# A change to a kernel

A Trainium2 kernel in raw Bass. Each change is traced through the code before it is run; then its result is given, and at the end why.

## The inputs

From the reference program:

~~~python
D_MODEL = 1024
BATCH = 1
SEQ = 256
DEPTH = 2
GRID_W = 64
CTX_LEN = 256
GROUP_W = D_MODEL // 4
HEAD_DIM = 64
N_HEADS_GROUP = GROUP_W // HEAD_DIM
SC_KERNEL = 3
MLA_Q_RANK = 256
MLA_KV_RANK = 128
MLA_NOPE = 64
MLA_ROPE = 32
MLA_V = 64
MLA_SCALE = (MLA_NOPE + MLA_ROPE) ** -0.5
Q_BLOCK = 128
CF_KERNEL = 31
NA_ROWS = 8
NA_COLS = 16
NA_SCALE = HEAD_DIM ** -0.5
ROPE_BASE = 10000.0
MLP_HIDDEN = 4 * D_MODEL
N_MOD = 6
EPS = 1e-6
SC_END = 3 * GROUP_W
MLA_Q_END = SC_END + MLA_Q_RANK
MLA_KV_END = MLA_Q_END + MLA_KV_RANK + MLA_ROPE
CF_END = MLA_KV_END + 2 * GROUP_W
NA_Q_END = CF_END + GROUP_W
P_IN = NA_Q_END + 2 * GROUP_W
DEPTH_2 = 1
A_HEADS = 4
A_QK_DIM = 64
A_V_DIM = 2 * A_QK_DIM
A_WIDTH = A_HEADS * A_V_DIM
B_PAIRS = ((128, 1), (512, 4), (2048, 16))
B_GROUPS = len(B_PAIRS)
B_HEADS = 4
B_HEAD_DIM = 128
B_WIDTH = B_HEADS * B_HEAD_DIM
B_BLOCK = 128
A_Q_COLS = A_HEADS * 2 * A_QK_DIM
A_K_COLS = A_HEADS * 2 * A_QK_DIM
A_V_COLS = A_HEADS * A_V_DIM
def setup_inputs(seed=0):
    out = dict(first_inputs(seed))
    for name, value in second_inputs(seed + 1).items():
        if name != "x":
            out[name + "_2"] = value
    return out
def setup_inputs(seed=0):
    import zlib
    import numpy as np
    out = dict(_drawn_inputs(seed))
    spreads = {}
    factors = {'g_q': 8.0,
     'g_kv': 3.326,
     'cf_b_dw': 3.828,
     'cf_ln_b': 5.745,
     'na_rpb': 38.264,
     'conv_b_2': 7.253,
     'cf_ln_g': 2.827}
    for name, (base, spread) in spreads.items():
        noise = np.random.default_rng([zlib.crc32(name.encode()), seed]).standard_normal(out[name].shape)
        drawn = base * np.exp(spread * noise) if base else spread * noise
        out[name] = __import__('jax').numpy.asarray(drawn.astype(out[name].dtype))
    for name, factor in factors.items():
        out[name] = (out[name] * factor).astype(out[name].dtype)
    return out
~~~

## The kernel

This version passes the check below. Parts that the changes do not touch are left out, as marked.

~~~python
import numpy as np
from contextlib import ExitStack
import concourse.bass as bass
from concourse import mybir
D = 1024
SEQ = 256
CTX = 256
NT_ALL = SEQ + CTX
DEPTH = 2
KT = D // 128
GRID = 64
HEADS = 4
# ... lines 13 to 98 left out
        at = ROW_SECTIONS.index((l, sec)) + 1
# ... lines 100 to 140 left out
class At:
    def __init__(self, first, per=0, i=0):
        self.first, self.per, self.i = first, per, i
    def __add__(self, n):
        return At(self.first + n, self.per, self.i)
    def value(self, count):
        if not self.per:
            return count(self.first)
        step = count(self.first + self.per + 2) - count(self.first + 2)
        return self.i * step + (count(self.first + self.per) - step)
    @property
    def slot(self):
        return self.first % SLOTS
    @property
    def pair(self):
        return self.first % 2
HEAD_A = 6
def head_steps(j):
    n = j - HEAD_A
    return [(head, step) for step, at in (("scores", 0), ("transposes", 2), ("values", 3))
            for head in range(HEADS) if n == 4 * head + at]
def causal(qt):
    return 128 * qt, 128 + 128 * qt
A_WIDTH = 384
B_WIDTHS = (384, 768)
OA_SUMS, OA_RSTD = 112, 120
HUGE = 3.0e38
def feature_columns():
    cols, at = {}, 0
    def add(key, n):
        nonlocal at
        cols[key] = at
        at += n
    add("c", 16)
    for l in range(DEPTH):
        for key, n in (("g_pre_mix", 8), ("g_pre_mlp", 8), ("w_sc", 6), ("g_q", 2), ("g_kv", 1),
                       ("cf_w", 62), ("cf_b", 2), ("ln_g", 2), ("ln_b", 2), ("b_mod", 48), ("gpost", 16)):
            add((key, l), n)
    for key, n in (("conv_w2", 132), ("conv_b2", 44), ("head_g2", 1)):
        add(key, n)
    cols["n"] = at
    return cols
FC = feature_columns()
C_IDENT, C_ONES, C_SWAP, C_COS, C_SIN, C_INV, C_EPS, C_ZERO, C_SIGN = 0, 128, 256, 384, 640, 896, 898, 899, 900
C_MEAN = 902
C_N = 960
U_N = 12416
LATENT_STD, LATENT_RSTD = 64, 72
CF_MEAN_VAR, CF_STD, CF_PARTS = 112, 120, 128
f32, f32r, i32 = mybir.dt.float32, mybir.dt.float32r, mybir.dt.int32
ALU, ACT, AX = mybir.AluOpType, mybir.ActivationFunctionType, mybir.AxisListType
SMALL_N = 2 * 384 + 512 + 512
FIRST_LAYER = {"small_in": 16, "bias_in": 16, "latent_sq": 2, "mla_mm": 4, "mla_in": 2, "cf_act": 2, "cf_tanh": 2, "cf_hi": 2, "cf_var": 2, "sc_y": 2, "hidden": 16, "squared": 16}
FIRST_LAYER.update({step: 16 for step in ("scores", "nmax", "exp", "p", "pt_mm", "pt_act", "pt_dve", "o_mm")})
FIRST_LAYER.update({step: 8 for step in ("o_hi", "o_lo")})
FIRST_LAYER.update({"tok_out": 6, "tok_down": 6 * GROUPS1})
HF_PARTS = 4
OCCUPIED, OCCUPIED_FIRST = 2, 3
def first_count(name, t):
    return (2 if name == 'ffn' else 0) + t + 1
def h_count(name, tiles, kt):
    return kt + 1 if name == "mix0" else HF_PARTS * (tiles - 1) + kt // 2 + 1
def step_of(tiles, t, half):
    return t if tiles == 4 else 2 * t + half
def unit_banks(k, c, tiles, t, half):
    if KINDS[c.first] == "out" and t == 0:
        return k.banks(4 + half, 512)
    if KINDS[c.first] == "mix":
        return k.banks(2 * (c + half).pair + t, 512)
    at = c + step_of(tiles, t, half)
    return k.banks(2 * at.pair + (half if tiles == 4 else 0), 512)
def unit_wait(k, eng, c, tiles, t, half, name, l, before=0):
    if t == tiles - 1:
        done = c + 2 + half if KINDS[c.first] == "mix" else c + 2 * half + 1
        eng.wait_ge(k.chunk_mm, done.value(lambda n: n + 1))
    else:
        k.wait(eng, name, l, before + 2 * t + half + 1)
class Core:
    def __init__(self, nc, stack):
        def sb(name, shape, dt=f32, to=stack):
            return to.enter_context(nc.sbuf_tensor(name, shape, dt))
        def sem(name):
            return stack.enter_context(nc.semaphore(name))
        self.nc = nc
        loaded = ExitStack()
        self.w = sb("w", [128, SLOTS, CHUNK], f32, loaded)
        loaded.close()
        self.w_lo = sb("w_lo", [128, SLOTS, CHUNK], f32r)
        self.w_hi = sb("w_hi", [128, SLOTS, CHUNK], f32r)
        self.X = sb("X", [128, 4, D])
        self.Y = sb("Y", [128, 4, D])
        self.h_hi = sb("h_hi", [128, KT * NT_ALL], f32r)
        scratch = ExitStack()
        self.hs = sb("hs", [128, KT * NT_ALL], f32, scratch)
        scratch.close()
        self.h_lo = sb("h_lo", [128, KT * NT_ALL], f32r)
        self.GA = sb("GA", [128, 4, D])
        attention = ExitStack()
        self.U = sb("U", [128, U_N], f32, attention)
        attention.close()
        self.g_hi = sb("g_hi", [128, KT * NT_ALL], f32r)
        self.g_lo = sb("g_lo", [128, KT * NT_ALL], f32r)
        self.R = sb("R", [128, 2, 1024])
        self.hf = sb("hf", [128, 2, 1024])
        sb("U_end", [128, U_N - 2 * KT * NT_ALL - 4096])
        self.SW = sb("SW", [128, SMALL_N])
        self.C = sb("C", [128, C_N])
        self.cond = sb("cond", [128, KT * 32])
        self.mod = sb("mod", [128, DEPTH * 6 * 16])
        self.tiny = sb("tiny", [128, 152])
        self.F = sb("F", [128, FC["n"]])
        self.rows = self.U[:, 10240:10240 + D]
        self.start_rows = self.U[:, 8192:8192 + D]
        self.cft = self.hs[:, 4 * NT_ALL:6 * NT_ALL]
        self.ps = stack.enter_context(nc.psum_tensor("ps", [128, 8, 512], f32))
# ... lines 256 to 269 left out
    def wait(self, eng, name, l, value):
        eng.wait_ge(self.s(name), value + l * FIRST_LAYER.get(name, 1))
    def banks(self, b, n, at=0, parts=slice(0, 128)):
        flat = self.ps[:, :, :].rearrange("p b n -> p (b n)")
        return flat[parts, b * 512 + at:b * 512 + at + n]
    def two(self, c, n, parts=slice(0, 128)):
        return self.ps[parts, 2 * c.pair:2 * c.pair + 2, 0:n]
# ... lines 277 to 283 left out
    def wait(self, n=None):
        self.eng.wait_ge(self.sem, self.base + (self.n if n is None else n))
# ... lines 286 to 294 left out
def feed_hi(k, act, c, halves=(0, 1)):
# ... lines 296 to 298 left out
    for n_half in halves:
        half = slice(n_half * HALF, n_half * HALF + HALF)
        act.activation(k.w_hi[:, c.slot, half], k.w[:, c.slot, half], ACT.Copy).then_inc(k.hi_done, 1)
def feed_lo(k, dve, c, halves=(0, 1)):
    if c.first >= N_CHUNKS or KINDS[c.first] == "mod":
        return
    for n_half in halves:
        half = slice(n_half * HALF, n_half * HALF + HALF)
# ... lines 307 to 309 left out
def sync_program(k, sp, t):
# ... lines 311 to 321 left out
    for n in range(START_CHUNKS):
        sp.dma_start(start_chunk(k, n), t["start"][n]).then_inc(start_in(k, n), 16)
        if n in (3, 5):
            load(At((n - 3) // 2))
    sp.wait_ge(k.s("start_mm"), 1)
    load(At(2))
    load(At(3))
    whole = N_CHUNKS // SLOTS
    with sp.Fori(0, whole - 1) as i:
        for r in range(SLOTS):
            load(At(SLOTS + r, SLOTS, i))
    for n in range(whole * SLOTS, N_CHUNKS):
        load(At(n))
    out = t["out"].rearrange("o (t p) d -> p (o t) d", p=128)
    sp.wait_ge(k.s("res", "ffn"), 1)
    sp.dma_start(out[:, 0, :], k.X[:, 0, :]).then_inc(k.s("out_done"), 16)
    for half in range(2):
        part = slice(half * 512, half * 512 + 512)
        sp.wait_ge(k.s("res", "ffn"), 2 + half)
        sp.dma_start(out[:, 1, part], k.X[:, 1, part]).then_inc(k.s("out_done"), 16)
    sp.wait_ge(k.s("out_done"), 48)
def start_in(k, n):
    return k.w_loaded[(n + 2) % SLOTS] if n < 4 else k.s("start_in", n - 4)
def start_chunk(k, n):
    if n < 2:
        return k.w[:, 2 + n, :]
    if n < 6:
        return k.U[:, (n - 2) * CHUNK:(n - 1) * CHUNK]
    return k.GA[:, 2 * (n - 6):2 * (n - 6) + 2, :].rearrange("p a d -> p (a d)")
def block_buffer(k, n):
    return (k.hf[:, 0, :], k.hf[:, 1, :], k.SW[:, 0:D])[n % BLOCK_BUFFERS]
def block_in(k, n):
    return k.s("block_in", n % BLOCK_BUFFERS)
def rows_in(k):
    return k.s("rows_in")
def condition_rows(k):
    return k.GA[:, 0:2, :]
def mixer_buffers(k):
    U, Yf = k.U, k.Y[:, :, :].rearrange("p t d -> p (t d)")
    b = {}
    for name, at, n in (("bias", 0, 2048), ("pt", 5120, 2048), ("kn", 7168, 1024), ("kr", 8192, 512), ("qn", 8704, 1024),
                        ("qr", 9728, 512), ("sc_in", 10240, 1032), ("cf_acc", 11328, 1024),
                        ("cf_in", 2048, 1144), ("cf_a", 3200, 1024), ("cf_g", 4224, 1024), ("sq", 3200, 1024),
                        ("rope", 3200, 256), ("sc_x", 4224, 1024), ("ckv", 5248, 512), ("cq", 5760, 1024),
                        ("ckv_sq", 6784, 512)):
        b[name] = U[:, at:at + n]
    b["p"] = [U[:, at:at + 1024] for at in (2048, 3072, 4096)]
    b["sc_b"] = Yf[:, 0:1024]
    for name, at in (("na_q", 0), ("na_k", 1024), ("na_v", 2048), ("v", 3072)):
        b[name] = Yf[:, at:at + 1024]
    return b
def attention_units(l):
    stages = [("mla", 0, 512, 2), ("mla", 256, 256, 2), ("na", 0, 512, 6), ("na", 256, 256, 6)]
    return [(kind, pair, qt, q0, nk, kt0) for kind, q0, nk, kt0 in stages if l == 0 or q0 == 0
            for qt in range(2) for pair in range(2)]
def out_feeds(l, units):
    if l == 0:
        return {(units - 4, "middle"): (0, 0), (units - 4, "end"): (0, 1), (units - 3, "middle"): (1, 0),
                (units - 3, "end"): (1, 1)}
    return {}
PASSES = (("hi", "hi"), ("hi", "lo"), ("lo", "hi"))
def chunk_waits(k, pe, c):
    for sem, count in ((k.act_read, ACT_READ_COUNT), (k.dve_read, DVE_READ_COUNT)):
        if c.first >= 2 and count[c.first - 2]:
            pe.wait_ge(sem, c.value(lambda n: count[n - 2]))
def half_wait(k, pe, c, half):
    pe.wait_ge(k.lo_done, c.value(lambda n: 2 * SPLIT_COUNT[n] + half - 1))
def to_features(k, pe, c, h, kts, width, tiles, n, stride, before_kt=None, middle=None, last_first=None):
    chunk_waits(k, pe, c)
    w = {"hi": k.w_hi, "lo": k.w_lo}
    for j in range(tiles):
        for kt in range(kts):
            if j == 0 and kt * width in (0, HALF):
                half_wait(k, pe, c, kt * width // HALF)
            if j == 0 and before_kt:
                before_kt(kt)
            for p, (a, b) in enumerate(PASSES):
                at = kt * width + j * 128
                last = pe.matmul(k.banks(2 * c.pair, n, j * (512 if tiles == 2 else n)), w[a][:, c.slot, at:at + 128],
                                 h[b][:, kt * stride:kt * stride + n],
                                 start=kt == 0 and p == 0, stop=kt == kts - 1 and p == 2)
        if j == 0 and middle:
            middle()
        if j == 0 and last_first:
            last.then_inc(k.s(last_first), 1)
    last.then_inc(k.chunk_mm, 1)
def to_values(k, pe, c, h, n_tiles, stride, middle=None):
    chunk_waits(k, pe, c)
    w = {"hi": k.w_hi, "lo": k.w_lo}
    for t in range(n_tiles):
        for kt in range(KT):
            if t == 0 and kt in (0, 4):
                half_wait(k, pe, c, kt // 4)
            for p, (a, b) in enumerate(PASSES):
                at = kt * stride + t * 128
                last = pe.matmul(k.banks(2 * c.pair, 256, t * (512 if n_tiles == 2 else 256)),
                                 h[a][:, at:at + 128], w[b][:, c.slot, kt * 256:kt * 256 + 256],
                                 start=kt == 0 and p == 0, stop=kt == KT - 1 and p == 2)
        if t == 1 and middle:
            middle()
    last.then_inc(k.chunk_mm, 1)
def to_tokens(k, pe, c, h, kts, tiles, stride, name, late=None, after=None, before={}):
    w = {"hi": k.w_hi, "lo": k.w_lo}
    per = kts // 2
    for t in range(tiles):
        for half in range(2):
            if tiles == 2 or half == 0:
                chunk_waits(k, pe, c + step_of(tiles, t, half))
            for kt in range(kts):
                chunk, local = c + 2 * half + kt // per, kt % per
# ... lines 432 to 474 left out
def halves_of_tokens(k, pe, c, h, name):
    w = {"hi": k.w_hi, "lo": k.w_lo}
    for part in range(2):
        for n in range(2):
# ... lines 479 to 481 left out
            for j in range(2):
                for kt in range(KT):
# ... lines 484 to 487 left out
                    for p, (a, b) in enumerate(PASSES):
                        at, tok = kt * 256 + j * 128, kt * NT_ALL + part * 256
                        last = pe.matmul(k.banks(2 * chunk.pair, 256, j * 512 + part * 256),
# ... lines 491 to 502 left out
        last = pe.transpose(k.banks(4 + 2 * (t % 2), 128, kt * 128), k.Y[:, t, kt * 128:kt * 128 + 128],
                            k.C[:, C_IDENT:C_IDENT + 128])
        if kt in (3, 7):
            last.then_inc(k.s("tp", name), 1)
def first_chunk(k, pe, c, h, name, t):
    w = {"hi": k.w_hi, "lo": k.w_lo}
    stride = NT_ALL if name == "mlp1" else SEQ
    to = k.banks(2 * c.pair, 256, t * 512 + (0 if name == "mix2" else 256))
# ... lines 511 to 517 left out
        at = kt * stride + t * 128
# ... lines 519 to 525 left out
def first_turned(k, pe, c, name, t):
    pe.wait_ge(k.s("first_copy"), first_count(name, t))
    for j in range(2):
        at = t * 256 + j * 128
        last = pe.transpose(k.banks(2 * c.pair, 128, j * 512 + t * 128), k.R[:, 0, at:at + 128],
# ... lines 531 to 533 left out
def last_tile(k, pe, c, h, name):
# ... lines 535 to 539 left out
    else:
        occupied(k, pe, 2 * (1 - c.pair) + (name == "mix2"), OCCUPIED)
# ... lines 542 to 553 left out
        last = pe.transpose(k.banks(4 + kt % 4, 128, t * 128), k.Y[:, t, kt * 128:kt * 128 + 128],
                            k.C[:, C_IDENT:C_IDENT + 128])
# ... lines 556 to 560 left out
def pe_mod_step(k, pe, n, bank):
# ... lines 562 to 564 left out
    if kind == "rows":
        for j in range(2):
            c = At(mod_chunk(l, sec, part) + j)
            pe.wait_ge(k.w_loaded[c.slot], 16 * (c.first // SLOTS + 2))
            for kt in range(KT):
                g = kt % 4
                last = pe.matmul(k.banks(bank, 256, j * 256, slice(32 * g, 32 * g + 32)), k.cond[:, kt * 32:kt * 32 + 32],
# ... lines 572 to 598 left out
        for j in [part] if l == 0 else range(2):
            for kt in range(2):
                at = 1280 + kt * 256 + j * 128
                last = pe.matmul(k.banks(bank, nq, 0 if l == 0 else j * nq), k.SW[:, at:at + 128],
                                 mixer_buffers(k)["cf_acc"][:, kt * nq:kt * nq + nq], start=kt == 0, stop=kt == 1)
        last.then_inc(k.s("mod_mm"), 1)
    else:
        v, half = part // 2, part % 2
        vector_wait(k, pe, l, sec)
        for kt in range(4):
            at = feature(l, sec) + (4 * half + kt) * 2 + v
            last = pe.matmul(k.banks(bank, 128, kt * 128), k.mod[:, at:at + 1].broadcast_to([128, 128]),
                             k.C[:, C_IDENT:C_IDENT + 128], start=True, stop=True)
        last.then_inc(k.s("mod_mm"), 1)
def start_rows(k, pe, n, j, bank):
    _, _, sec, part = MOD_STEPS[n]
    chunk = 4 * part + 2 * sec + j
    if n and j == 0:
        pe.wait_ge(k.s("mod_read"), n)
    pe.wait_ge(start_in(k, chunk), 16)
    for kt in range(KT):
        g = kt % 4
        last = pe.matmul(k.banks(bank, 256, j * 256, slice(32 * g, 32 * g + 32)), k.cond[:, kt * 32:kt * 32 + 32],
                         start_chunk(k, chunk)[:, kt * 256:kt * 256 + 256], start=kt < 4, stop=kt >= 4)
    if j == 1:
        last.then_inc(k.s("start_mm"), 1)
def start_features(k, pe, n, bank):
    part = MOD_STEPS[n][3]
    pe.wait_ge(k.s("mod_read"), n)
    for kt in range(4):
        at = part * 512 + kt * 128
        last = pe.transpose(k.banks(bank, 128, kt * 128), k.start_rows[:, at:at + 128], k.C[:, C_IDENT:C_IDENT + 128])
    last.then_inc(k.s("mod_mm"), 1)
def contraction_half(k, pe, c, h, part, js, ahead=None):
    w = {"hi": k.w_hi, "lo": k.w_lo}
    for j in js:
        for kt in range(4 * part, 4 * part + 4):
            if j == 0 and kt % 4 == 0:
                half_wait(k, pe, c, part)
            if j == 0 and ahead:
                ahead(kt)
            at = kt * 256 + j * 128
            for p, (a, b) in enumerate(PASSES):
                last = pe.matmul(k.banks(2 * c.pair, NT_ALL, j * 512), w[a][:, c.slot, at:at + 128],
                                 h[b][:, kt * NT_ALL:kt * NT_ALL + NT_ALL],
                                 start=kt == 0 and p == 0, stop=kt == KT - 1 and p == 2)
    if part == 1:
        last.then_inc(k.chunk_mm, 1)
def pe_start(k, pe):
    h = {"hi": k.h_hi, "lo": k.h_lo}
    first, second = At(FIRST["win", 0]), At(FIRST["win", 0] + 1)
    def ready(kt):
        pe.wait_ge(k.s("h", "mix0"), h_count("mix0", 4, kt))
        if kt in (2, 3):
            start_rows(k, pe, 4, kt - 2, 3)
    pe.wait_ge(k.s("cond"), 1)
    for j in range(2):
        start_rows(k, pe, 0, j, 3)
    pe.wait_ge(k.s("consts_in"), 16)
    start_features(k, pe, 1, 3)
    for j in range(2):
        start_rows(k, pe, 2, j, 3)
        pe_transposed(k, pe, "mix0", 4, j)
    start_features(k, pe, 3, 3)
    for kt in (2, 3):
        pe_transposed(k, pe, "mix0", 4, kt)
    occupied(k, pe, 2, OCCUPIED_FIRST)
    contraction_half(k, pe, first, h, 0, (0, 1), ready)
    for kt in range(4, 7):
        pe_transposed(k, pe, "mix0", 4, kt)
    start_features(k, pe, 5, 3)
    pe.wait_ge(k.s("hf", "mix0"), 4)
    for j in range(2):
        start_rows(k, pe, 6, j, 7)
    contraction_half(k, pe, second, h, 0, (0,))
    start_features(k, pe, 7, 7)
    contraction_half(k, pe, second, h, 0, (1,))
    pe.wait_ge(k.s("mod_read"), START_STEPS)
    pe_transposed(k, pe, "mix0", 4, 7)
    contraction_half(k, pe, first, h, 1, (0, 1), ready)
    contraction_half(k, pe, second, h, 1, (0, 1))
def pe_mixers(k, pe, l):
    b = mixer_buffers(k)
    nq = NT_ALL if l == 0 else SEQ
    swap, ident = k.C[:, C_SWAP:C_SWAP + 128], k.C[:, C_IDENT:C_IDENT + 128]
    h = {"hi": k.h_hi, "lo": k.h_lo}
    c0 = FIRST["win", l]
    def query(j, to):
        for kt in range(2):
            last = pe.matmul(k.banks(to, nq), k.SW[:, kt * 384 + j * 128:kt * 384 + j * 128 + 128],
                             b["cq"][:, kt * nq:kt * nq + nq], start=kt == 0, stop=kt == 1)
        return last
    def latent_squares():
        k.wait(pe, "latent_sq", l, 2)
        mean_kv, mean_q = (k.C[:, C_MEAN + n:C_MEAN + n + 1].broadcast_to([128, 64]) for n in range(2))
        for t in range(4):
            pe.matmul(k.banks(4, 64, t * 64), b["ckv_sq"][:, t * 128:t * 128 + 128], mean_kv, start=True, stop=True)
        for t in range(nq // 128):
            for kt in range(2):
                last = pe.matmul(k.banks(4, 64, 256 + t * 64), b["sq"][:, kt * nq + t * 128:kt * nq + t * 128 + 128],
                                 mean_q, start=kt == 0, stop=kt == 1)
        last.then_inc(k.s("latent_ssq"), 1)
    def latent_rows():
        k.wait(pe, "latent_rstd", l, 1)
        for bank, first, tiles in ((5, 0, 4), (6, 4, nq // 128)):
            for t in range(tiles):
                at = LATENT_RSTD + first + t
                last = pe.matmul(k.banks(bank, 128, t * 128), k.tiny[:, at:at + 1].broadcast_to([128, 128]), ident,
                                 start=True, stop=True)
        last.then_inc(k.s("latent_bc"), 1)
    def rotary_and_keys():
# ... lines 710 to 712 left out
        query(2, 7).then_inc(k.s("mla_mm"), 1)
        for j in range(2):
            last = pe.matmul(k.banks(5 + j, 512), k.SW[:, 768 + j * 128:768 + j * 128 + 128], b["ckv"],
                             start=True, stop=True)
        last.then_inc(k.s("mla_mm"), 1)
    def queries_and_values():
        k.wait(pe, "qr", l, 1)
        query(0, 7)
        k.wait(pe, "mla_in", l, 1)
        query(1, 4).then_inc(k.s("mla_mm"), 1)
        k.wait(pe, "mla_kv", l, 1)
        for t in range(4):
            last = pe.matmul(k.banks(5, 256, t * 256), b["ckv"][:, t * 128:t * 128 + 128], k.SW[:, 1024:1280],
                             start=True, stop=True)
        last.then_inc(k.s("mla_mm"), 1)
    def rotary_queries():
        k.wait(pe, "mla_q", l, 1)
        pe.matmul(k.banks(7, 256), swap, b["qr"][:, 0:256], start=True, stop=True).then_inc(k.s("swap"), 1)
    units = attention_units(l)
    def scores(i):
        kind, pair, qt, q0, nk, _ = units[i]
        k0 = 0 if nk == 512 else 256
        if i == 0:
            k.wait(pe, "mla_in", l, 2)
        if i >= 2:
            k.wait(pe, "exp", l, i - 1)
        qa, ka = pair * nq + q0 + qt * 128, pair * 512 + k0
        for e in range(2):
            rows = slice(64 * e, 64 * e + 64)
            q, key = (b["qn"], b["kn"]) if kind == "mla" else (b["na_q"], b["na_k"])
            last = pe.matmul(k.banks(4 + 2 * (i % 2) + e, nk), q[rows, qa:qa + 128], key[rows, ka:ka + nk],
                             start=True, stop=kind == "na")
        if kind == "mla":
            for e in range(2):
                rot, q = slice(64 * pair + 32 * e, 64 * pair + 32 * e + 32), q0 + qt * 128
                last = pe.matmul(k.banks(4 + 2 * (i % 2) + e, nk), b["qr"][rot, q:q + 128], b["kr"][rot, k0:k0 + nk],
                                 start=False, stop=True)
        last.then_inc(k.s("scores"), 1)
    def transposes(i):
        nk = units[i][4]
        if i >= 1:
            k.wait(pe, "pt_act", l, i)
            k.wait(pe, "pt_dve", l, i)
        k.wait(pe, "p", l, i + 1)
        for e in range(2):
            for kt in range(nk // 128):
                last = pe.transpose(k.banks(e, 128, kt * 128),
                                    b["p"][i % 3][:, e * nk + kt * 128:e * nk + kt * 128 + 128], ident)
        last.then_inc(k.s("pt_mm"), 1)
    def values(i):
        kind, pair, qt, q0, nk, _ = units[i]
        v = b["v"] if kind == "mla" else b["na_v"]
        t0 = 0 if nk == 512 else 2
        k.wait(pe, "pt_act", l, i + 1)
        k.wait(pe, "pt_dve", l, i + 1)
        if pair == 0 and i >= 2:
            k.wait(pe, "o_lo", l, i // 2)
        for kt in range(nk // 128):
            for e in range(2):
                at = (t0 + kt) * 256 + (2 * pair + e) * 64
                pt = (i % 2) * 1024 + e * 512 + kt * 128
                last = pe.matmul(k.banks(2, 128, pair * 128, slice(64 * e, 64 * e + 64)), v[:, at:at + 64],
                                 b["pt"][:, pt:pt + 128], start=kt == 0, stop=kt == nk // 128 - 1)
        last.then_inc(k.s("o_mm"), 1)
    middle = {4: latent_squares, 9: lambda: scores(1)}
    tokens_ready = {j: lambda kt, tiles=tiles: pe.wait_ge(k.s("h", f"mix{l}"), h_count(f"mix{l}", tiles, kt))
                    for j, tiles in ((0, 2), (2, 4)) if l}
    after = {4: latent_rows, 5: rotary_and_keys, 6: queries_and_values, 7: rotary_queries, 8: lambda: scores(0)}
    for j, kind in enumerate(WIN):
        n = NT_ALL if kind in WIN_ALL_TOKENS else nq
        if l == 0 and j < 2:
            continue
        if kind == "nv":
            to_values(k, pe, At(c0 + j), h, 4, NT_ALL, middle.get(j))
        else:
            to_features(k, pe, At(c0 + j), h, KT, 256, 2, n, NT_ALL, before_kt=tokens_ready.get(j), middle=middle.get(j))
        if l == 1 and j == 0:
            pe_tile(k, pe, "mix1", 3)
        if j in after:
            after[j]()
    def fill(i, slot):
        for n in FILL[l][i][slot]:
            pe_mod_step(k, pe, n, 3)
    end = len(units)
    for i in range(end - 2):
        scores(i + 2)
        if i == 0:
            for reads, count in ((k.act_read, ACT_READ_COUNT), (k.dve_read, DVE_READ_COUNT)):
                pe.wait_ge(reads, count[c0 + 9])
        fill(i, 0)
        transposes(i)
        fill(i, 1)
        if i >= 1:
            values(i - 1)
        fill(i, 2)
    transposes(end - 2)
    values(end - 3)
    def mixed(t):
        return lambda: k.wait(pe, "o_lo", l, end // 2 - (4 if l == 0 else 2) + t + 1)
    def convolved():
        pe.wait_ge(k.s("mod_read"), cf_step(l, "cf_pw", CF_HALVES[l] - 1) + 1)
    k.wait(pe, "sc_y", l, 2)
    k.wait(pe, "o_lo", l, 4 if l == 0 else 2)
    tiles = 4 if l == 0 else 2
    before = {(t, 0, 6): mixed(t) for t in range(tiles)}
    before.update({(0, 0, 4): convolved, (0, 1, 0): lambda: transposes(end - 1), (0, 1, 2): lambda: values(end - 2),
                   (0, 1, 4): lambda: values(end - 1)})
    if l == 0:
        before[1, 0, 0] = mixed(3)
    else:
        for n, at in zip(OUT_STEPS, ((0, 0, 5), (0, 1, 3))):
            before[at] = lambda n=n: pe_mod_step(k, pe, n, 3)
    to_tokens(k, pe, At(FIRST["out", l]), h, KT, tiles, NT_ALL, "tok_out", after=f"mlp{l}", before=before)
def pe_mlp(k, pe, l):
    tiles = 4 if l == 0 else 2
    n = tiles * 128
    h, g = {"hi": k.h_hi, "lo": k.h_lo}, {"hi": k.g_hi, "lo": k.g_lo}
    c0 = FIRST["mlp", l]
# ... lines 831 to 850 left out
def pe_second(k, pe):
# ... lines 852 to 855 left out
    def step_a(hd, step):
        if step == "scores":
# ... lines 858 to 861 left out
            for qt in range(2):
                at, width = causal(qt)
                for cmp in range(2):
                    rows = slice(64 * cmp, 64 * cmp + 64)
# ... lines 866 to 984 left out
    for name, at, n in (("qa", 0, 1024), ("ka", 1024, 1024), ("va", 2048, 1024), ("qb", 3072, 3072),
                        ("kb", 6144, 3072), ("vb", 9216, 3072), ("gate", 0, 3072), ("z", 4096, 2048),
                        ("zb", 6144, 2048)):
        b[name] = k.U[:, at:at + n]
    for name, at, n in (("pa", 0, 4 * A_WIDTH), ("oa_sq", 1536, 256), ("pta", 2048, 2 * A_WIDTH), ("pb", 0, 1152), ("ptb", 1536, 1152),
                        ("swapped", 3072, 1024), ("gate_end", 3072, 1024)):
# ... lines 991 to 1002 left out
def col(k, at, n=1):
    return k.F[:, at:at + n]
def mod_col(of, l, sec, kt, v):
    at = feature(l, sec) + kt * 2 + v
# ... lines 1007 to 1019 left out
        last = act.activation(k.hf[:, kt % 2, part * 256:part * 256 + 256], k.banks(4 + kt % 4, 256, part * 256),
                              ACT.Identity, bias=shift(kt, part), scale=gain(kt, part))
# ... lines 1022 to 1028 left out
def act_mod_step(k, act, n, bank):
# ... lines 1030 to 1048 left out
    elif kind == "cf_pw":
        nq = 256 * CF_HALVES[l]
        act.wait_ge(k.s("mod_mm"), mod_mm_count(n + 1))
        hk = k.h_hi[:, :].rearrange("p (k n) -> p k n", k=KT)
        to = hk[:, 4 + part, :] if l == 0 else hk[:, 4:6, 0:nq]
# ... lines 1054 to 1094 left out
        self.before, self.ga, self.gain, self.shift = before, ga, gain, shift
# ... lines 1096 to 1104 left out
    last = GROUPS1 - 1
# ... lines 1106 to 1124 left out
def act_tail(k, act, o, f):
    eps = k.C[:, C_EPS:C_EPS + 1]
    def squares(t, half):
        at = tail_columns(t)
        part = slice(half * 512, half * 512 + 512)
# ... lines 1130 to 1146 left out
        at = tail_columns(t)
# ... lines 1148 to 1167 left out
    def turn(t):
        act.wait_ge(k.s("first_mm"), first_count(f.to, t))
        act.activation(k.R[:, 0, t * 256:t * 256 + 256], k.banks(2 * f.c.pair, 256, t * 512 + 256),
# ... lines 1171 to 1214 left out
def act_take(k, act, c, out, width, at, func=None, scale=1.0):
    act.wait_ge(k.chunk_mm, c.value(lambda n: n + 1))
    return act.activation(out, k.banks(2 * c.pair, width, at), func or ACT.Copy, scale=scale)
def act_mixers(k, act, o, l):
# ... lines 1219 to 1237 left out
        last = None
# ... lines 1239 to 1241 left out
            act.wait_ge(k.chunk_mm, c.first + 1)
            last = act.activation(b["cf_g"][:, 0:2 * n].rearrange("p (t n) -> p t n", t=2), k.two(c, n), ACT.Sigmoid)
        elif kind == "kv":
            last = act_take(k, act, c, b["kr"], 512, 512)
        elif kind == "q":
            last = act_take(k, act, c, b["cq"][:, 0:n], n, 0)
        elif kind == "nk":
            last = act_take(k, act, c, b["na_k"][:, 0:n], n, 0)
        elif kind == "nq":
            last = act_take(k, act, c, b["na_q"][:, 0:n], n, 0, scale=NA_SCALE)
        elif kind == "nv":
            last = act_take(k, act, c, b["na_v"][:, 0:512], 512, 0)
        if last is not None:
            last.then_inc(k.act_read, 1)
        if kind == "q":
            act.wait_ge(k.dve_read, DVE_READ_COUNT[c0 + 2])
            act.activation(b["ckv_sq"], b["ckv"], ACT.Square).then_inc(k.s("latent_sq"), 1)
            act.wait_ge(k.act_read, ACT_READ_COUNT[c0 + 3])
            act.wait_ge(k.dve_read, DVE_READ_COUNT[c0 + 3])
            act.activation(b["sq"][:, 0:2 * nq], b["cq"][:, 0:2 * nq], ACT.Square).then_inc(k.s("latent_sq"), 1)
            k.wait(act, "latent_ssq", l, 1)
            tiles = 4 + nq // 128
            means = k.banks(4, 512).rearrange("p (t n) -> p t n", n=64)[:, 0:tiles, 0]
            act.activation(k.tiny[:, LATENT_STD:LATENT_STD + tiles], means, ACT.Sqrt,
                           bias=eps).then_inc(k.s("latent_std"), 1)
        elif kind == "sc_c":
            k.wait(act, "mla_mm", l, 2)
            act.activation(b["kn"], k.banks(5, 1024), ACT.Copy).then_inc(k.s("mla_kv"), 1)
        elif kind == "sc_b":
            k.wait(act, "mla_mm", l, 3)
            for part, bank in enumerate((7, 4)):
                last = act.activation(b["qn"][:, part * nq:part * nq + nq], k.banks(bank, nq), ACT.Copy,
                                      scale=MLA_SCALE)
            last.then_inc(k.s("mla_q"), 1)
        elif kind == "nk":
            k.wait(act, "sc_done", l, 1)
        elif kind == "nq":
            k.wait(act, "cf_conv", l, 1)
            exps(0)
            exps(1)
    hk = k.h_hi[:, :].rearrange("p (k n) -> p k n", k=KT)
    act.activation(hk[:, 0:2, 0:nq], b["sc_x"][:, 0:2 * nq].rearrange("p (k n) -> p k n", k=2),
                   ACT.Copy).then_inc(k.s("sc_y"), 1)
    k.wait(act, "sc_y", l, 2)
    def transposed(i):
        nk = units[i][4]
        k.wait(act, "pt_mm", l, i + 1)
        if i >= 2:
            k.wait(act, "o_mm", l, i - 1)
        act.activation(b["pt"][:, (i % 2) * 1024:(i % 2) * 1024 + nk], k.banks(0, nk),
                       ACT.Copy).then_inc(k.s("pt_act"), 1)
    def outputs(i):
        kind, pair, qt, q0, nk, kt0 = units[i]
        k.wait(act, "o_mm", l, i + 1)
        at = q0 + qt * 128
        act.activation(hk[:, kt0:kt0 + 2, at:at + 128], k.banks(2, 256).rearrange("p (k n) -> p k n", k=2),
                       ACT.Copy).then_inc(k.s("o_hi"), 1)
    def fill(i, slot):
        for n in FILL[l][i][slot]:
            act_mod_step(k, act, n, 3)
        if (i, slot) == CF_STATISTICS[l][0]:
            act_cf_statistics(k, act, l)
    end = len(units)
    out = At(FIRST["out", l])
    feeds = out_feeds(l, end)
    def feed(at):
        if at in feeds:
            feed_hi(k, act, out + feeds[at][0], feeds[at][1:])
    for i in range(end - 2):
        fill(i, 0)
        transposed(i)
        feed((i, "middle"))
        fill(i, 1)
        if i >= 1 and units[i - 1][1] == 1:
            outputs(i - 1)
        fill(i, 2)
        exps(i + 2)
        feed((i, "end"))
    transposed(end - 2)
    outputs(end - 3)
    act_feed_rest(k, act, out)
    if l == 1:
        act_mod_step(k, act, OUT_STEPS[0], 3)
    transposed(end - 1)
    if l == 1:
        act_mod_step(k, act, OUT_STEPS[1], 3)
    outputs(end - 1)
def act_mlp(k, act, o, l):
    tiles = 4 if l == 0 else 2
    n = tiles * 128
    vector_wait(k, act, l, 4)
    act_tail(k, act, o, out_tail(k, l))
    if l == DEPTH - 1:
        act.wait_ge(k.s("angles"), 1)
        act.activation(k.GA[:, 3, :], k.GA[:, 3, :], ACT.Sin).then_inc(k.s("tables"), 1)
        act.wait_ge(k.s("lam_sums"), 1)
        act.activation(k.tiny[:, 66:68], k.tiny[:, 64:66], ACT.Exp).then_inc(k.s("lam_exp"), 1)
    c0 = FIRST["mlp", l]
    def group(at, i, first, last):
        for j in range(4):
            c = at(j)
            feed_hi(k, act, c + 2)
            act.wait_ge(k.chunk_mm, c.value(lambda m: m + 1))
            if j >= 2:
                k.wait(act, "hidden", l, i * 4 + (j - 1))
            act.activation(k.R[:, j % 2, 0:2 * n].rearrange("p (t n) -> p t n", t=2), k.two(c, n),
                           ACT.Relu).then_inc(k.act_read, 1)
            act.wait_ge(k.act_read, c.value(lambda m: ACT_READ_COUNT[m]))
            act.activation(k.R[:, j % 2, 0:2 * n], k.R[:, j % 2, 0:2 * n],
                           ACT.Square).then_inc(k.s("squared"), 1)
            if first and j == 0:
                act.wait_ge(rows_in(k), 32)
                act.activation(condition_rows(k), condition_rows(k), ACT.Silu).then_inc(k.s("cond"), 1)
# ... lines 1355 to 1372 left out
def act_second(k, act, o):
# ... lines 1374 to 1420 left out
        at = 2048 + two * 512
# ... lines 1422 to 1450 left out
        at = 3072 + hd * 256
# ... lines 1452 to 1454 left out
    for j in range(4):
        feed_hi(k, act, At(FIRST["mix2"] + j + 2))
        if j >= 2:
            act.wait_ge(k.s("z_f"), j - 1)
            at = slice((j - 2) * 1024, (j - 1) * 1024)
# ... lines 1460 to 1465 left out
    def group(i, g0, steps):
        per = 12 if steps == 4 else 0
        for st in range(steps):
            for kind in range(2):
# ... lines 1470 to 1479 left out
                for t in range(2):
# ... lines 1481 to 1487 left out
                    last = act.activation(k.R[:, st % 2, kind * 512 + t * 256:kind * 512 + t * 256 + 256],
                                          k.banks(2 * c.pair, 256, t * 512), ACT.Identity,
# ... lines 1490 to 1504 left out
def scalar_program(k, act):
# ... lines 1506 to 1508 left out
    act.activation(k.cond[:, :].rearrange("p (k n) -> p k n", n=32)[:, :, 0:2],
                   k.F[:, 0:16].rearrange("p (k n) -> p k n", n=2), ACT.Silu).then_inc(k.s("cond"), 1)
# ... lines 1511 to 1529 left out
def dve_tail(k, dve, o, f):
    def product(t, half):
        part = slice(half * 512, half * 512 + 512)
# ... lines 1533 to 1544 left out
    def residual(t):
        at = tail_columns(t)
# ... lines 1547 to 1549 left out
        for part in (slice(0, 512), slice(512, 1024)) if f.to is None and t else (slice(0, 1024),):
            dve.scalar_tensor_tensor(k.X[:, t, part], k.R[:, t % 2, part], tiny(k, at["rstd1"]), k.X[:, t, part],
                                     ALU.mult, ALU.add).then_inc(k.s("res", f.of), 1)
    def scaled(t, src):
        for part in (slice(0, 512), slice(512, 1024)):
# ... lines 1555 to 1557 left out
        at = tail_columns(t)
# ... lines 1559 to 1572 left out
        at = tail_columns(t)
# ... lines 1574 to 1577 left out
    def features(t, parts):
        for part in parts:
            tok = slice(t * 128, t * 128 + 128)
# ... lines 1581 to 1629 left out
def dve_take(k, dve, c, out, width, at, scale=None):
    dve.wait_ge(k.chunk_mm, c.value(lambda n: n + 1))
    if scale is None:
        return dve.tensor_copy(out, k.banks(2 * c.pair, width, at))
    return dve.tensor_scalar(out, k.banks(2 * c.pair, width, at), scale, None, ALU.mult)
# ... lines 1635 to 1641 left out
        last = dve.tensor_scalar(x, x, k.tiny[:, mean:mean + 1], k.tiny[:, CF_STD + t:CF_STD + t + 1],
                                 ALU.subtract, ALU.mult)
    last.then_inc(k.s("cf_norm"), 1)
def dve_mod_step(k, dve, n, bank, o=None):
# ... lines 1646 to 1660 left out
    elif kind == "cf_pw":
        nq = 256 * CF_HALVES[l]
        hk, lk = (h[:, :].rearrange("p (k n) -> p k n", k=KT) for h in (k.h_hi, k.h_lo))
        at = (slice(None), 4 + part) if l == 0 else (slice(None), slice(4, 6), slice(0, nq))
        src = k.banks(bank, 512) if l == 0 else k.banks(bank, 512).rearrange("p (k n) -> p k n", k=2)
        k.wait(dve, "cf_hi", l, part + 1)
        dve.scalar_tensor_tensor(lk[at], src, 0.5, hk[at].bitcast(f32), ALU.mult,
# ... lines 1668 to 1670 left out
    at = feature(l, sec)
# ... lines 1672 to 1693 left out
        at, step = feature(0, sec) + part * 8, n // 2
# ... lines 1695 to 1718 left out
def dve_mixers(k, dve, o, l):
# ... lines 1720 to 1727 left out
    def zeros():
        dve.wait_ge(k.s("h", f"mix{l}"), h_count(f"mix{l}", 4, KT - 1))
        for ends in (slice(0, 15), slice(271, 286)):
            o.then(dve.memset(cf_in[:, :, 0:seg, ends], 0.0))
        for ends in (slice(0, 1), slice(257, 258)):
# ... lines 1733 to 1801 left out
    def maxima(i):
        kind, pair, qt, q0, nk, _ = units[i]
        k.wait(dve, "scores", l, i + 1)
        sc2 = k.ps[:, 4 + 2 * (i % 2):6 + 2 * (i % 2), :]
        if kind == "na" and q0 == 0:
            k.wait(dve, "bias_in", l, 16)
            bias = b["bias"].rearrange("p (h q n) -> p h q n", h=HEADS, q=2)[:, 2 * pair:2 * pair + 2, qt, :]
# ... lines 1809 to 1819 left out
        last.then_inc(k.s("p"), 1)
    for j, kind in enumerate(WIN):
        c = At(c0 + j)
        if l == 0 or j:
            feed_lo(k, dve, c + 2)
        n = NT_ALL if kind in WIN_ALL_TOKENS else nq
        if kind in ("cf_a", "sc_x", "sc_b"):
            dve_take(k, dve, c, b[kind][:, n:2 * n], n, 512).then_inc(k.dve_read, 1)
            if l == 1 and j == 0:
                feed_lo(k, dve, c + 2)
                zeros()
        elif kind == "cf_g":
            dve.wait_ge(k.act_read, ACT_READ_COUNT[c.first])
            dve.wait_ge(k.dve_read, DVE_READ_COUNT[c.first - 1])
            o.link(dve.tensor_tensor(cf_in[:, :, 0:seg, 15:271],
                                     b["cf_a"][:, 0:2 * n].rearrange("p (k s n) -> p k s n", k=2, s=seg),
                                     b["cf_g"][:, 0:2 * n].rearrange("p (k s n) -> p k s n", k=2, s=seg), ALU.mult))
        elif kind == "kv":
            dve_take(k, dve, c, b["ckv"], 512, 0).then_inc(k.dve_read, 1)
        elif kind == "q":
            dve_take(k, dve, c, b["cq"][:, n:2 * n], n, 512).then_inc(k.dve_read, 1)
        elif kind == "nk":
            dve_take(k, dve, c, b["na_k"][:, n:2 * n], n, 512).then_inc(k.dve_read, 1)
        elif kind == "nq":
            dve_take(k, dve, c, b["na_q"][:, n:2 * n], n, 512, NA_SCALE).then_inc(k.dve_read, 1)
        elif kind == "nv":
            dve_take(k, dve, c, b["na_v"][:, 512:1024], 512, 512).then_inc(k.dve_read, 1)
        elif kind == "sc_c":
            dve.wait_ge(k.chunk_mm, c.first + 1)
            dve.wait_ge(k.act_read, ACT_READ_COUNT[c.first])
            dve.wait_ge(k.dve_read, DVE_READ_COUNT[c.first - 1])
            dve.tensor_tensor(sc_in[:, :, 0:seg, 1:257],
                              k.two(c, n).rearrange("p k (s n) -> p k s n", s=seg), scx,
                              ALU.mult).then_inc(k.dve_read, 1)
        between(kind)
        conv_taps(TAPS[l][j] - (TAPS_FIRST if kind == "q" else 0))
        if kind == "nq":
            maxima(0)
            maxima(1)
            probabilities(0)
    hk, lk = (h[:, :].rearrange("p (k n) -> p k n", k=KT) for h in (k.h_hi, k.h_lo))
    k.wait(dve, "sc_y", l, 1)
    dve.tensor_tensor(lk[:, 0:2, 0:nq], b["sc_x"][:, 0:2 * nq].rearrange("p (k n) -> p k n", k=2),
                      hk[:, 0:2, 0:nq].bitcast(f32), ALU.subtract).then_inc(k.s("sc_y"), 1)
    def transposed(i):
        nk = units[i][4]
        k.wait(dve, "pt_mm", l, i + 1)
        if i >= 2:
            k.wait(dve, "o_mm", l, i - 1)
        at = (i % 2) * 1024 + 512
        dve.tensor_copy(b["pt"][:, at:at + nk], k.banks(1, nk)).then_inc(k.s("pt_dve"), 1)
    def outputs(i):
        kind, pair, qt, q0, nk, kt0 = units[i]
        k.wait(dve, "o_hi", l, i // 2 + 1)
        at = q0 + qt * 128
        dve.tensor_tensor(lk[:, kt0:kt0 + 2, at:at + 128], k.banks(2, 256).rearrange("p (k n) -> p k n", k=2),
                          hk[:, kt0:kt0 + 2, at:at + 128].bitcast(f32), ALU.subtract).then_inc(k.s("o_lo"), 1)
    def fill(i, slot):
        for n in FILL[l][i][slot]:
            dve_mod_step(k, dve, n, 3, o)
        if (i, slot) == CF_STATISTICS[l][1]:
            dve_cf_norm(k, dve, o, l)
    end = len(units)
    out = At(FIRST["out", l])
    feeds = out_feeds(l, end)
    def feed(at):
        if at in feeds:
            feed_lo(k, dve, out + feeds[at][0], feeds[at][1:])
    for i in range(end - 2):
        maxima(i + 2)
        if i >= 2 and units[i - 2][1] == 1:
            outputs(i - 2)
        fill(i, 0)
        probabilities(i + 1)
        transposed(i)
        feed((i, "middle"))
        fill(i, 1)
        fill(i, 2)
        feed((i, "end"))
    probabilities(end - 1)
    transposed(end - 2)
    outputs(end - 3)
    dve_feed_rest(k, dve, out)
    transposed(end - 1)
    outputs(end - 1)
def row_block(k, dve, o, n):
    l, sec, kt = ROW_BLOCKS[n]
    dve.wait_ge(block_in(k, n), 16 * (n // BLOCK_BUFFERS + 1))
    if n == 0:
        dve.wait_ge(k.s("cond"), 2)
    at, bias = feature(l, sec), col(k, FC["b_mod", l] + sec * KT + kt)
    block, rows = block_buffer(k, n), condition_rows(k)
    to = [k.mod[:, at + 2 * kt + v:at + 2 * kt + v + 1] for v in range(2)]
    if vectors_of(l, sec) == 2:
        if n:
            o.wait()
        o.then(dve.tensor_tensor_reduce(k.banks(6, D), block, rows[:, 1, :], 1.0, bias, ALU.mult, ALU.add, to[1]))
        o.wait()
    dve.tensor_tensor_reduce(block, block, rows[:, 0, :], 1.0, bias, ALU.mult, ALU.add,
                             to[0]).then_inc(k.s("row_block"), 1)
    if kt < KT - 1 or sec not in GATE_SECTIONS + tuple(GAIN_SECTIONS):
        return
    of = k.mod[:, at:at + 16].rearrange("p (k v) -> p k v", v=2)[:, :, 0:vectors_of(l, sec)]
    each = lambda first: col(k, first, KT).unsqueeze(2).broadcast_to([128, KT, vectors_of(l, sec)])
    dve.wait_ge(k.s("row_block"), n + 1)
    if sec in GAIN_SECTIONS:
        last = dve.scalar_tensor_tensor(of, of, 1.0, each(FC[GAIN_SECTIONS[sec], l]), ALU.add, ALU.mult)
    else:
        last = dve.tensor_tensor(of, of, each(FC["gpost", l] + GATE_SECTIONS.index(sec) * KT), ALU.mult)
    last.then_inc(k.s("row_section"), 1)
def row_slot(k, dve, o, slot):
    for n in ROW_SLOTS[slot] if slot < len(ROW_SLOTS) else ():
        row_block(k, dve, o, n)
def dve_down(k, dve, o, c, tiles, name, l=0, before=0, slot=None):
    units = [(t, half) for t in range(tiles) for half in range(2)]
    for n, (t, half) in enumerate(units):
# ... lines 1936 to 1942 left out
        if tiles == 4:
            y, products = k.Y[:, t, :], k.banks(2 * step.pair, 1024)
# ... lines 1945 to 1961 left out
        at = (lambda j: At(c0 + 8 * i + j)) if last or l == 0 else (lambda j: At(c0 + j, 8, i))
# ... lines 1963 to 1991 left out
def dve_second(k, dve, o):
# ... lines 1993 to 2000 left out
        at, width = (j // 5 * 256, 512) if KINDS[c.first] == "va" else ((j - 18) * 256, 1536)
        dve_take(k, dve, c, b[KINDS[c.first]][:, width + at:width + at + 256], 256, 512).then_inc(k.dve_read, 1)
    def rotated(c, j):
        kind = KINDS[c.first]
        turned = j - 1 if j < 5 else j - 2
        at = {"qa": j - 1, "ka": j - 3, "qb": j - 6, "kb": j - 12}[kind] * 512
# ... lines 2007 to 2010 left out
        for q in range(128 // wide):
            src, dst = slice(q * wide, q * wide + wide), slice((q ^ 1) * wide, (q ^ 1) * wide + wide)
# ... lines 2013 to 2073 left out
        at = 2048 + two * 512
# ... lines 2075 to 2104 left out
        at = 3072 + hd * 256
# ... lines 2106 to 2108 left out
    for j in range(4):
# ... lines 2110 to 2113 left out
        dve.tensor_tensor(to, k.banks(2 * c.pair, 1024), gate_columns(b, j * 1024, 1024),
                          ALU.mult).then_inc(k.dve_read, 1)
        if j >= 2:
            dve.wait_ge(k.dve_read, DVE_READ_COUNT[c.first])
            z, at = b["z"][:, (j - 2) * 1024:(j - 1) * 1024], slice((j - 2) * 1024, (j - 1) * 1024)
# ... lines 2119 to 2123 left out
    def conv(i, g0, st, per, c, kind, tap, t):
# ... lines 2125 to 2128 left out
        return dve.scalar_tensor_tensor(r, k.banks(2 * c.pair, 254 + tap, t * 512), k.F[:, bass.ds(tile, 1)], r,
# ... lines 2130 to 2178 left out
def vector_program(k, dve):
    o = Order(dve, k.dve_order)
    dve.memset(k.cond[:, :], 0.0).then_inc(k.s("cond_zero"), 1)
# ... lines 2182 to 2323 left out
def feature_vectors(a):
    cond = np.stack([a["c"][0], a["c_ctx"]])
    out = {"c": features(cond).reshape(128, 2, 8).transpose(0, 2, 1).reshape(128, 16)}
# ... lines 2327 to 2405 left out
~~~

## The check

Each version is built for the chip and then run in the instruction-level simulator with its race detector on. The run must end, and the outputs must be finite and agree with the reference within bounds. A version can fail by a data race, a semaphore race, a deadlock, NaN or inf, wrong values, a read of memory that it has not written, or a refusal by the build. The simulator fills memory that was never written with NaN and refuses most reads of bytes that still belong to an earlier tile. The race detector takes semaphore waits and drains, with what follows from them, as order. Queue order serves between TensorE's matmuls and transposes, except in the row-tile case below; on another engine it does not order a compute instruction's write after an earlier compute instruction's read, whatever the distance. It also counts as data races, when nothing orders them, two engines on one PSUM bank and 32-partition quadrant, reads included; two matmuls from different row tiles of one tiling mode into one bank and quadrant; and two Pool instructions in which different Q7 cores both read or both write the same 16 partitions, the cores being counted from each operand's start partition. A wait on an engine's compute instruction covers its earlier compute instructions. Most reads of SBUF or PSUM bytes last written under another tensor's name are refused, padding included.

## Change 1, to the kernel above

~~~diff
--- before.py
+++ after.py
@@ -374,6 +374,8 @@
     stages = [("mla", 0, 512, 2), ("mla", 256, 256, 2), ("na", 0, 512, 6), ("na", 256, 256, 6)]
     return [(kind, pair, qt, q0, nk, kt0) for kind, q0, nk, kt0 in stages if l == 0 or q0 == 0
             for qt in range(2) for pair in range(2)]
+def out_at(i):
+    return 256 * (i // 2 % 2)
 def out_feeds(l, units):
     if l == 0:
         return {(units - 4, "middle"): (0, 0), (units - 4, "end"): (0, 1), (units - 3, "middle"): (1, 0),
@@ -765,13 +767,13 @@
         t0 = 0 if nk == 512 else 2
         k.wait(pe, "pt_act", l, i + 1)
         k.wait(pe, "pt_dve", l, i + 1)
-        if pair == 0 and i >= 2:
-            k.wait(pe, "o_lo", l, i // 2)
+        if pair == 0 and i >= 4:
+            k.wait(pe, "o_lo", l, i // 2 - 1)
         for kt in range(nk // 128):
             for e in range(2):
                 at = (t0 + kt) * 256 + (2 * pair + e) * 64
                 pt = (i % 2) * 1024 + e * 512 + kt * 128
-                last = pe.matmul(k.banks(2, 128, pair * 128, slice(64 * e, 64 * e + 64)), v[:, at:at + 64],
+                last = pe.matmul(k.banks(2, 128, out_at(i) + pair * 128, slice(64 * e, 64 * e + 64)), v[:, at:at + 64],
                                  b["pt"][:, pt:pt + 128], start=kt == 0, stop=kt == nk // 128 - 1)
         last.then_inc(k.s("o_mm"), 1)
     middle = {4: latent_squares, 9: lambda: scores(1)}
@@ -1294,7 +1296,7 @@
         kind, pair, qt, q0, nk, kt0 = units[i]
         k.wait(act, "o_mm", l, i + 1)
         at = q0 + qt * 128
-        act.activation(hk[:, kt0:kt0 + 2, at:at + 128], k.banks(2, 256).rearrange("p (k n) -> p k n", k=2),
+        act.activation(hk[:, kt0:kt0 + 2, at:at + 128], k.banks(2, 256, out_at(i)).rearrange("p (k n) -> p k n", k=2),
                        ACT.Copy).then_inc(k.s("o_hi"), 1)
     def fill(i, slot):
         for n in FILL[l][i][slot]:
@@ -1872,7 +1874,7 @@
         kind, pair, qt, q0, nk, kt0 = units[i]
         k.wait(dve, "o_hi", l, i // 2 + 1)
         at = q0 + qt * 128
-        dve.tensor_tensor(lk[:, kt0:kt0 + 2, at:at + 128], k.banks(2, 256).rearrange("p (k n) -> p k n", k=2),
+        dve.tensor_tensor(lk[:, kt0:kt0 + 2, at:at + 128], k.banks(2, 256, out_at(i)).rearrange("p (k n) -> p k n", k=2),
                           hk[:, kt0:kt0 + 2, at:at + 128].bitcast(f32), ALU.subtract).then_inc(k.s("o_lo"), 1)
     def fill(i, slot):
         for n in FILL[l][i][slot]:
~~~

### Trace

1. Hunks in order.
 - New helper `out_at(i)` returns `256 * (i // 2 % 2)`: columns 0 or 256.
 - PE `values(i)`: the wait `o_lo >= i // 2` for pair 0, `i >= 2` becomes `o_lo >= i // 2 - 1` for `i >= 4`. The output moves to PSUM bank 2, column `out_at(i) + pair * 128`.
 - ACT `outputs(i)` reads `k.banks(2, 256, out_at(i))` and increments `o_hi`.
 - DVE `outputs(i)` reads the same columns and increments `o_lo`.

2. Shapes and columns. `banks(b, n, at)` gives flat columns `b * 512 + at` onward. Units 0, 1 give `out_at` 0, units 2, 3 give 256, units 4, 5 give 0, units 14, 15 give 256. The largest column is 256+128+128 = 512, so bank 2 is never left. Reads are called for odd i, and `out_at(3)` = 256 matches `out_at(2)`. The fp32 views stay `[128, 2, 128]`, legal for both engines. Every column read was written by the same unit pair.

3. Does `start=True` for the new half damage the other half? By the Trainium skill's PSUM page it clears has_written bits over the bank in the written quadrants, not data. Units are issued serially on PE, and each group ends before the next unit starts. Rows 0–63 and 64–127 lie in different quadrants. The values survive.

4. Same-column reuse: `values(4)` rewrites columns 0–127, last read by `outputs(1)`, whose DVE increment is the first `o_lo`. The new wait is `4 // 2 - 1` = 1. At i=12 it is 5, covering `outputs(9)`, which read the same half. At i=14 it is 6, covering `outputs(11)`. Byte overlap is closed by this line.

5. Both halves are still in bank 2. The PSUM page says that two engines on one bank and quadrant collide even at disjoint columns, and the check counts that. Is `values(2)` ordered after `outputs(1)`? `pair == 0 and i >= 4` gives it no `o_lo` wait. PE calls it in loop trip 3, after `scores(5)`, `fill(3, 0)`, `transposes(3)`, `fill(3, 1)`.

6. Other waits on that path, layer 0: `scores(5)` waits `exp >= 4`, so exps 0 to 3. ACT issues `exps(3)` in trip 1, while `outputs(1)` is in trip 2. `transposes(3)` waits `pt_act >= 3` and `pt_dve >= 3`: these are `transposed(2)`. On ACT trip 2 the order is `transposed(2)`, then `outputs(1)`, so this count does not cover the read. `p >= 4` is `probabilities(3)`, in DVE trip 2, and needs only `exps(3)`. `values(2)` itself repeats `pt_act >= 3`, `pt_dve >= 3`.

7. On DVE, `outputs(1)` is in trip 3, after `maxima(5)` and before `probabilities(4)`. Everything PE has waited on is from DVE trip 2 or earlier. So PE may write bank 2 columns 256–383, all quadrants, while DVE reads columns 0–255 there.

8. Middle trip: `values(4)` in PE trip 5 waits `o_lo >= 1`. `outputs(3)` gives `o_lo` = 2 in DVE trip 5. The PE waits are `exp >= 6`, `pt_act >= 5`, `pt_dve >= 5`, `p >= 6`; the last two are from DVE trip 4, and ACT's `outputs(3)` follows `transposed(4)` in trip 4. The same gap occurs.

9. Could `fill` order it? The steps in FILL and the start of `pe_mod_step` are left out. A PE step waiting for the DVE read of another step in the same trip would cover `outputs`, but it would have to do so in every odd trip of both layers. No printed line shows that.

10. Last trip: `values(14)` runs inside `to_tokens` at (0, 1, 2). The new wait is 6, while `outputs(13)` makes 7. `dve_feed_rest` follows `outputs(13)` on DVE, so a weight-half wait for out chunk 2 may cover it; those lines are left out. Trips 3 to 13 do not depend on it.

11. Deadlock: the new waits are weaker than the old ones and every increment remains, so no cycle is added. `mixed(t)` and its `o_lo` counts are unchanged.

12. Weighing: values, bounds and has_written hold. The removed order was also what kept PE out of bank 2 during the ACT and DVE reads, and the half split does not replace it. The first meeting is expected at `values(2)` in layer 0 against `outputs(1)`, reported as a PSUM bank conflict. Only unseen fill waits could hide it.

Verdict before the run: it fails with a data race (chance of passing: 7 in 100).

### Result

The version failed with a data race.

~~~text
PsumBankConflict: PSUM bank conflict (core 0): DVE READ(ps) and the earlier PE WRITE(ps) both use PSUM bank 2, partitions 0-31, and nothing orders them: the earlier instruction is PE instruction #820 and engine DVE is only synchronized with PE instructions through #805.
Prior Instruction I-1277 :  PE Matmult out=[dt.float32@ps_set+1280:[[4096, 64], [1, 128]]] in=[dt.float32@U_set+5248:[[12416, 128], [1, 128]], dt.float32@Y_set+3328:[[4096, 128], [1, 64]]] start_tensor_calc=False stop_tensor_calc=False tile_size=(128, 64) tile_position=(0, 0) 
Current Instruction I-11199 : DVE TensorTensor wait:S[o_hi]>=1 out=[dt.float32r@h_lo_set+1024:[[4096, 128], [512, 2], [1, 128]]] in=[dt.float32@ps_set+1024:[[4096, 128], [1, 256]], dt.float32@h_hi_set+1024:[[4096, 128], [512, 2], [1, 128]]] op=AluOpType.subtract  update:S[o_lo]++1
~~~

## Why change 1 failed

Another version passed the same check. Against the failing version (the hunks that bear on the fault; 2 others are left out):

~~~diff
--- before.py
+++ after.py
@@ -374,8 +374,6 @@
     stages = [("mla", 0, 512, 2), ("mla", 256, 256, 2), ("na", 0, 512, 6), ("na", 256, 256, 6)]
     return [(kind, pair, qt, q0, nk, kt0) for kind, q0, nk, kt0 in stages if l == 0 or q0 == 0
             for qt in range(2) for pair in range(2)]
-def out_at(i):
-    return 256 * (i // 2 % 2)
 def out_feeds(l, units):
     if l == 0:
         return {(units - 4, "middle"): (0, 0), (units - 4, "end"): (0, 1), (units - 3, "middle"): (1, 0),
@@ -767,13 +767,13 @@
         t0 = 0 if nk == 512 else 2
         k.wait(pe, "pt_act", l, i + 1)
         k.wait(pe, "pt_dve", l, i + 1)
-        if pair == 0 and i >= 4:
-            k.wait(pe, "o_lo", l, i // 2 - 1)
+        if pair == 0 and i >= 2:
+            k.wait(pe, "o_lo", l, i // 2)
         for kt in range(nk // 128):
             for e in range(2):
                 at = (t0 + kt) * 256 + (2 * pair + e) * 64
                 pt = (i % 2) * 1024 + e * 512 + kt * 128
-                last = pe.matmul(k.banks(2, 128, out_at(i) + pair * 128, slice(64 * e, 64 * e + 64)), v[:, at:at + 64],
+                last = pe.matmul(k.banks(2, 128, pair * 128, slice(64 * e, 64 * e + 64)), v[:, at:at + 64],
                                  b["pt"][:, pt:pt + 128], start=kt == 0, stop=kt == nk // 128 - 1)
         last.then_inc(k.s("o_mm"), 1)
     middle = {4: latent_squares, 9: lambda: scores(1)}
@@ -1296,7 +1296,7 @@
         kind, pair, qt, q0, nk, kt0 = units[i]
         k.wait(act, "o_mm", l, i + 1)
         at = q0 + qt * 128
-        act.activation(hk[:, kt0:kt0 + 2, at:at + 128], k.banks(2, 256, out_at(i)).rearrange("p (k n) -> p k n", k=2),
+        act.activation(hk[:, kt0:kt0 + 2, at:at + 128], k.banks(2, 256).rearrange("p (k n) -> p k n", k=2),
                        ACT.Copy).then_inc(k.s("o_hi"), 1)
     def fill(i, slot):
         for n in FILL[l][i][slot]:
@@ -1874,7 +1874,7 @@
         kind, pair, qt, q0, nk, kt0 = units[i]
         k.wait(dve, "o_hi", l, i // 2 + 1)
         at = q0 + qt * 128
-        dve.tensor_tensor(lk[:, kt0:kt0 + 2, at:at + 128], k.banks(2, 256, out_at(i)).rearrange("p (k n) -> p k n", k=2),
+        dve.tensor_tensor(lk[:, kt0:kt0 + 2, at:at + 128], k.banks(2, 256).rearrange("p (k n) -> p k n", k=2),
                           hk[:, kt0:kt0 + 2, at:at + 128].bitcast(f32), ALU.subtract).then_inc(k.s("o_lo"), 1)
     def fill(i, slot):
         for n in FILL[l][i][slot]:
~~~

The message names the pair. `ps_set+1280` is bank 2, column 256. `U_set+5248` and `Y_set+3328` are `pt` and `v` at kt=1, e=0, pair 0. The writer is therefore `values(2)`. The reader, with `wait:S[o_hi]>=1` and output at `h_lo_set+1024`, is DVE `outputs(1)` on columns 0 to 255.

`out_at` separates the bytes but not the bank. The new `if pair == 0 and i >= 4` leaves `values(2)` without any `o_lo` wait. PE reaches it in trip 3 after `exp >= 4`, `pt_act >= 3`, `pt_dve >= 3` and `p >= 4`. Both DVE counts come from trip 2, while DVE `outputs(1)` stands in trip 3. In the other direction, `o_hi >= 1` covers PE only as far as ACT had waited, `o_mm >= 2`, which does not include `values(2)`.

The deciding rule is in the stated check and in the skill's PSUM page: two engines on one bank and 32-partition quadrant conflict, even at disjoint columns.

The repair restores `if pair == 0 and i >= 2` with `i // 2`. `values(2)` then waits `o_lo >= 1`, the increment of `outputs(1)`. That wait is the cure; dropping `out_at` restores the single buffer that goes with it.

A chip could be harmed: the page reports PSUM_COLLISION, status 1004 and wrong reads when such accesses overlap in time. This version on a chip: not run.

The trace in hindsight. The forecast was right. Step 5 decided it by asking about the bank and quadrant after step 4 had closed the bytes. Steps 6 and 7 showed that PE's printed waits stop at DVE trip 2. Recounted: `values(2)` runs in trip 3, `scores(5)` needs `exp >= 4`, `values(4)` waits `o_lo >= 1` while `outputs(3)` makes 2, and `values(14)` waits 6 while `outputs(13)` makes 7. Steps 9 and 10 rested on left-out lines. The result settles step 9 for trip 3: no fill wait orders this pair. The later pairs of steps 8 and 10 are not run; for them the passing version restores the full `i // 2` wait.

To carry over. When a PSUM buffer is split into column halves and its reuse wait is relaxed, check that the halves lie in different banks or quadrants; otherwise every matmul into one half still needs order against ACT and DVE reads of the other.
